# A change to a kernel

A Trainium2 kernel in Tile. Each change is traced through the code before it is run; then its result is given, and at the end why.

## The inputs

From the reference program:

~~~python
D_MODEL = 1024
BATCH = 1
SEQ = 512
DEPTH = 1
PLE_DIM = 256
RMS_EPS = 1e-6
ROPE_THETA = 10000.0
RET_HEADS = 8
RET_DK = D_MODEL // RET_HEADS
RET_DV = 2 * RET_DK
RET_CHUNK = 128
RET_QK_W = RET_HEADS * RET_DK
RET_V_W = RET_HEADS * RET_DV
NSA_HEADS = 16
NSA_GROUPS = 2
NSA_HPG = NSA_HEADS // NSA_GROUPS
NSA_DH = 64
NSA_Q_W = NSA_HEADS * NSA_DH
NSA_KV_W = NSA_GROUPS * NSA_DH
NSA_GATE_W = 3 * NSA_HEADS
CMP_LEN = 32
CMP_STRIDE = 16
CMP_HIDDEN = 256
SEL_BLOCK = 64
SEL_TOPN = 8
WINDOW = 512
NSA_QBLOCK = 64
FORCE_SCORE = 1e6
NEG_INF = -1e30
MLP_HIDDEN = 4 * D_MODEL
IN_SPLITS = [RET_QK_W, RET_QK_W, RET_V_W, RET_V_W, NSA_Q_W] + [NSA_KV_W] * 6 + [NSA_GATE_W]
D_IN = sum(IN_SPLITS)
kernel_name = "hybrid_retention_nsa_gated_block"
_drawn_inputs = setup_inputs
def setup_inputs(seed: int = 0) -> dict:
    key = jax.random.key(seed)
    ks = jax.random.split(key, 24)
    nrm = lambda k, shape, fan_in: jax.random.normal(k, shape, jnp.float32) * (fan_in ** -0.5)
    gain = lambda k, shape: 1.0 + 0.02 * jax.random.normal(k, shape, jnp.float32)
    L = DEPTH
    offs = jax.random.randint(ks[2], (BATCH, 1), 0, 1024, dtype=jnp.int32)
    return {
        "x": jax.random.normal(ks[0], (BATCH, SEQ, D_MODEL), jnp.float32),
        "p": jax.random.normal(ks[1], (DEPTH, BATCH, SEQ, PLE_DIM), jnp.float32),
        "positions": offs + jnp.arange(SEQ, dtype=jnp.int32)[None, :],
        "norm_mix_g": gain(ks[3], (L, D_MODEL)),
        "w_in": nrm(ks[4], (L, D_MODEL, D_IN), D_MODEL),
        "ret_gn_g": gain(ks[5], (L, RET_V_W)),
        "w_ret_o": nrm(ks[6], (L, RET_V_W, D_MODEL), RET_V_W),
        "cmp_pe_k": 0.1 * jax.random.normal(ks[7], (L, CMP_LEN, NSA_DH), jnp.float32),
        "cmp_k_w1": nrm(ks[8], (L, CMP_LEN * NSA_DH, CMP_HIDDEN), CMP_LEN * NSA_DH),
        "cmp_k_w2": nrm(ks[9], (L, CMP_HIDDEN, NSA_DH), CMP_HIDDEN),
        "cmp_pe_v": 0.1 * jax.random.normal(ks[10], (L, CMP_LEN, NSA_DH), jnp.float32),
        "cmp_v_w1": nrm(ks[11], (L, CMP_LEN * NSA_DH, CMP_HIDDEN), CMP_LEN * NSA_DH),
        "cmp_v_w2": nrm(ks[12], (L, CMP_HIDDEN, NSA_DH), CMP_HIDDEN),
        "w_nsa_o": nrm(ks[13], (L, NSA_Q_W, D_MODEL), NSA_Q_W),
        "w_merge_gate": nrm(ks[14], (L, D_MODEL, 2 * D_MODEL), D_MODEL),
        "w_out": nrm(ks[15], (L, D_MODEL, D_MODEL), D_MODEL),
        "norm_mlp_g": gain(ks[16], (L, D_MODEL)),
        "w_mlp_up": nrm(ks[17], (L, D_MODEL, MLP_HIDDEN), D_MODEL),
        "w_mlp_down": nrm(ks[18], (L, MLP_HIDDEN, D_MODEL), MLP_HIDDEN),
        "norm_ple_g": gain(ks[19], (L, D_MODEL)),
        "w_ple_gate": nrm(ks[20], (L, D_MODEL, D_MODEL), D_MODEL),
        "w_ple_proj": nrm(ks[21], (L, PLE_DIM, D_MODEL), PLE_DIM),
        "norm_final_g": gain(ks[22], (D_MODEL,)),
    }
def setup_inputs(seed=0):
    import zlib
    import numpy as np
    out = dict(_drawn_inputs(seed))
    spreads = {}
    factors = {'norm_mix_g': 4.362,
     'ret_gn_g': 8.0,
     'cmp_pe_k': 22.559,
     'cmp_pe_v': 30.16,
     'norm_mlp_g': 12.611,
     'norm_ple_g': 200.0,
     'norm_final_g': 22.487,
     'w_ple_gate': 21.688,
     'p': 8.0,
     'w_ple_proj': 8.0}
    for name, (base, spread) in spreads.items():
        noise = np.random.default_rng([zlib.crc32(name.encode()), seed]).standard_normal(out[name].shape)
        drawn = base * np.exp(spread * noise) if base else spread * noise
        out[name] = __import__('jax').numpy.asarray(drawn.astype(out[name].dtype))
    for name, factor in factors.items():
        out[name] = (out[name] * factor).astype(out[name].dtype)
    return out
~~~

## The kernel

This version passes the check below. Parts that the changes do not touch are left out, as marked.

~~~python
from contextlib import ExitStack
import numpy as np
import concourse.bass as bass
import concourse.tile as tile
from concourse import mybir
F32 = mybir.dt.float32
F32R = mybir.dt.float32r
I32 = mybir.dt.int32
AF = mybir.ActivationFunctionType
ALU = mybir.AluOpType
AX = mybir.AxisListType
PSUM = bass.MemoryType.PSUM
P = 128
S = 512
D = 1024
KT = D // P
NH = 8
NQ = 4
EPS = 1e-6
NEG = -1e30
GELU_C = 0.7978845608028654
MAGIC = 1.5 * 2.0**23
MAGIC_HI = 1.5 * 2.0**33
TWO_PI_1 = 6.28125
TWO_PI_2 = 0.00193500518798828125
TWO_PI_3 = 6.283185307179586 - TWO_PI_1 - TWO_PI_2
HALF_SHUFFLE = [(j + 16) % 32 for j in range(32)]
C_ID, C_CADD, C_C01 = 0, 128, 256
C_INVR, C_SGNR, C_INVN, C_SGNN = 288, 289, 291, 292
C_COLS = 294
G_MIX, G_MLP, G_PLE, G_GN = 0, 8, 16, 24
class Piece:
    def __init__(self, src, n=1024, width=512, keep=None, mark=0):
        self.src, self.n, self.width = src, n, width
# ... lines 35 to 40 stand in the diff
                w = self.n // len(self.src)
                sp.dma_start(self.raw[:, i * w : (i + 1) * w], x)
        else:
            sp.dma_start(self.raw, self.src)
    def parts(self, c0=0, c1=None):
        return [(self, i) for i in range(c0 // self.width, -(-(c1 or self.n) // self.width))] if self.width else [(self, 0)]
    def cols(self, c0, c1):
        i = c0 // self.width
        c = slice(c0 - i * self.width, c1 - i * self.width)
        return self.hi[i][:, c], self.lo[i][:, c]
class Item:
    def __init__(self, cost, pe=None, post=None, parts=(), look=None, apart=False, eager=False):
        self.cost, self.pe, self.post, self.parts = cost, pe, post, tuple(parts)
        self.apart = apart
        self.eager = eager
        self.look = (4 - len(self.parts) if self.parts else 0) if look is None else look
def weave(a, b):
    ta, tb = sum(i.cost for i in a) or 1, sum(i.cost for i in b) or 1
    out, ca, cb = [], 0.0, 0.0
    a, b = list(a), list(b)
    while a or b:
        if not b or (a and ca / ta <= cb / tb):
            ca += a[0].cost
            out.append(a.pop(0))
        else:
            cb += b[0].cost
            out.append(b.pop(0))
    return out
class Op:
    def __init__(self, eng, cost, fn, deps=(), prio=0.0, take=(), give=()):
        self.eng, self.cost, self.fn, self.deps, self.prio = eng, cost, fn, [d for d in deps if d], prio
        self.take, self.give = tuple(take), tuple(give)
        self.end = None
def arrange(ops, rings):
# ... lines 75 to 77 left out
    slot, out = {}, []
    ops = list(ops)
    while ops:
        best = None
        for i, op in enumerate(ops):
            t, ok = free[op.eng], True
            for d in op.deps:
                if d.end is None:
# ... lines 86 to 90 left out
            for tag in op.take:
                k = len(ring[tag]) - rings[tag]
                if k >= 0:
                    if ring[tag][k] is None:
# ... lines 95 to 97 left out
            if ok and (best is None or (t, op.prio) < best[:2]):
                best = t, op.prio, i
        t, _, i = best
# ... lines 101 to 112 left out
def _layer_kernel(ctx, tc, a, out):
    nc = tc.nc
    pe, act, dve, pool, sp = nc.tensor, nc.scalar, nc.vector, nc.gpsimd, nc.sync
    ctx.enter_context(tc.manual_schedule())
    open_pools = {}
    P_ = {}
    def open_(name, **kw):
        g = tc.tile_pool(name=name, reuse_waits="tile", **kw)
        P_[name] = g.__enter__()
        open_pools[name] = g
        return P_[name]
    def close(*names):
        for n in names:
            open_pools.pop(n).__exit__(None, None, None)
    const = open_("const", bufs=1)
    wp = open_("wp", bufs=2)
    sm = open_("sm", bufs=2)
    dram = open_("dram", bufs=1, space=bass.MemoryType.DRAM)
    psp = open_("psp", bufs=1, space=PSUM)
    def bank(tag, shape=(P, S)):
        return psp.tile(list(shape), F32, tag=tag, name="ps_" + tag, bufs={"s": 2, "t": 2}.get(tag, 1))
    psp.tile([P, 2 * S], F32, tag="s", name="ps_s", bufs=2)
    order, pieces_ = [], []
    deferred = []
    done, issued = set(), [0]
    def issue(p):
        if p.keep:
            if p.raw is None:
                p.raw = P_[p.keep].tile([P, p.n], F32, name=f"raw_{p.keep}_{p.mark}")
                p.load(sp)
        elif p.raw is None:
            assert pieces_[issued[0]] is p
            issued[0] += 1
            p.raw = wp.tile([P, p.n], F32, tag="raw", name="raw", bufs=3)
            p.load(sp)
    def split(n, low=True, eng=dve):
        split_part(*order[n], low, eng)
# ... lines 150 to 155 stand in the diff
            return
        issue(p)
        if not p.width:
            return
        c = slice(i * p.width, min((i + 1) * p.width, p.n))
        if i not in p.hi:
            p.hi[i] = part_tile(p, i, c, "hi")
            act.activation(p.hi[i], p.raw[:, c], AF.Copy)
        if low and i not in p.lo:
            p.lo[i] = part_tile(p, i, c, "lo")
            eng.tensor_tensor(p.lo[i], p.raw[:, c], p.hi[i].bitcast(F32), op=ALU.subtract)
            if c.stop == p.n and not p.keep:
                used(p)
    def used(p):
        done.add(p)
        while issued[0] < len(pieces_) and (issued[0] < 3 or pieces_[issued[0] - 3] in done):
            issue(pieces_[issued[0]])
    def defer(fn):
        deferred.append(fn)
    def run(items):
        for it in items:
            order.extend(it.parts)
        for p, _ in order:
            if p not in pieces_ and not p.keep:
                pieces_.append(p)
        n = 0
        for it in items:
            for _ in it.parts:
                if not it.apart:
                    split(n, eng=pool if order[n][1] in order[n][0].other else dve)
                n += 1
            if it.pe:
                it.pe()
            for p, _ in it.parts:
                if not p.width and not p.keep:
                    used(p)
            if it.post and it.eager:
                it.post()
            ahead, j = it.look, n
            while ahead and j < len(order) and (order[j][0].raw is not None or order[j][0].keep):
                ahead -= bool(order[j][0].width)
                split(j, ahead > 0, pool if order[j][1] in order[j][0].other else dve)
                j += 1
            if it.pe and it.cost > 0.25:
                for fn in [deferred.pop(0) for _ in range(len(deferred))]:
                    fn()
            if it.post and not it.eager:
                it.post()
    def mm3(ps, sh, sl, mh, ml, first, last, again=False):
        pe.matmul(ps, sh, mh, start=first, stop=False, skip_group_check=again)
        pe.matmul(ps, sh, ml, start=False, stop=False, skip_group_check=again)
        pe.matmul(ps, sl, mh, start=False, stop=last, skip_group_check=again)
    def dense(tag, pieces, xs, post, nsub=2, off=0):
        st = {}
        get, nk = xs
        mats = [(pieces[(k + off) // 8], (k + off) % 8 * P, k) for k in range(nk)]
        its, seen = [], set()
        for part in np.array_split(np.arange(nk), nsub):
            mine = [mats[i] for i in part]
            new = []
            for p, c, _ in mine:
                for q in p.parts(c, c + P):
# ... lines 218 to 220 left out
            def go(mine=mine):
# ... lines 222 to 224 left out
                for p, c, k in mine:
                    mm3(st["ps"], *p.cols(c, c + P), *x[k], k == 0, k == nk - 1)
            fin = (lambda: post(st["ps"])) if part[-1] == nk - 1 else None
            its.append(Item(0.65 * len(mine), go, fin, new))
        return its
    def rsqrt(v, n, tag, eng=dve):
# ... lines 231 to 235 left out
        def then(o, x, c, op, z):
            if eng is pool:
# ... lines 238 to 250 left out
    def parts(pool_, t, tag, name, late=False, **kw):
        hi = pool_.tile(list(t.shape), F32R, tag=tag + "h", name=name + "h", **kw)
        lo = pool_.tile(list(t.shape), F32R, tag=tag + "l", name=name + "l", **kw)
        act.activation(hi, t, AF.Copy)
        low = lambda: dve.tensor_tensor(lo, t, hi.bitcast(F32), op=ALU.subtract)
        if late:
            defer(low)
        else:
            low()
        return hi, lo
    T = {"blk": {}}
# ... lines 262 to 269 left out
    pp_dram = dram.tile([P, NQ, D], F32, name="pp_dram")
    wb, sums = {}, {}
    for name in ("w_mlp_up", "w_mlp_down"):
        wb[name] = a[name].rearrange("(q i) k (j c) -> i j q k c", i=2, j=2)
        sums[name] = {x: dram.tile([16, P, S], F32, name=f"{x}_{name}") for x in ("s1", "s2", "s3", "s4")}
    def sum_steps(chunks):
        copies, adds = [], {}
        for c, (name, q0) in enumerate(chunks):
            q = slice(q0, q0 + 2)
            w = lambda i, j: wb[name][i, j, q].rearrange("q k c -> k q c")
            t = {x: v[q].rearrange("q k c -> k q c") for x, v in sums[name].items()}
# ... lines 281 to 284 left out
    def token_rstd(accs, tag, where="t"):
        def sums():
            ps = bank(where)
            for t in range(NQ):
                for i, acc in enumerate(accs):
                    pe.matmul(ps[:, 2 * t : 2 * t + 2], T[acc][:, t * P : (t + 1) * P], ones[:, 0:2], start=i == 0, stop=i == len(accs) - 1)
            T["ss"] = ps
        def after():
            v = sm.tile([P, NQ], F32, tag=tag + "v", name="v")
            dve.tensor_scalar(v, T["ss"][:, 0 : 2 * NQ].rearrange("p (t o) -> p t o", o=2)[:, :, 0], 1.0 / D, EPS, op0=ALU.mult, op1=ALU.add)
            T[tag] = rsqrt(v, NQ, tag)
        return Item(0.3, sums, after)
    def over_partitions(tag, dst, where="t"):
        def go():
# ... lines 299 to 301 left out
        return Item(0.9, go, lambda: act.activation(dst(), T["bc"], AF.Copy))
    items = []
    add = items.append
    def tables():
        H = S // 2
        def angles():
            ang, kk, kh = T["tb"] = [*(P_["n1"].tile([P, S], F32, name=f"tb{i}") for i in range(2)), P_["nx"].tile([P, S], F32, tag="nr1", name="tb2")]
            dve.tensor_copy(kk[:, 0:H], T["pos_i"])
            for i, ci in enumerate((C_INVN, C_INVR)):
                dve.tensor_scalar_mul(ang[:, i * H : (i + 1) * H], kk[:, 0:H], cst[:, ci : ci + 1])
# ... lines 312 to 326 left out
        def ends(n, name, cs, o):
            ang, kk, _ = T["tb"]
            s_ = slice(n * H, n * H + H)
            r_ = slice(64 * o, 64 * o + 64)
            for i in range(2):
                x_ = slice(64 * i, 64 * i + 64)
                c_ = slice(H * i, H * i + H)
                act.activation(T["sin_" + name][r_, c_], ang[x_, s_], AF.Sin, scale=cst[x_, cs + o : cs + o + 1])
                act.activation(T["cos_" + name][r_, c_], kk[x_, s_], AF.Sin, bias=half_pi[x_], scale=-1.0)
# ... lines 336 to 338 left out
    def load_positions(t):
        for i in range(2):
            sp.dma_start(t[64 * i : 64 * i + 64], a["positions"][:, i * (S // 2) : (i + 1) * (S // 2)].broadcast_to([64, S // 2]))
# ... lines 342 to 345 left out
    def start():
# ... lines 347 to 362 left out
        for k in range(2):
            sp.dma_start(pT[:, k, :], a["pT"][:, k, :])
            if k == 0:
                issue(w_pp[0])
        for k in range(0, KT, 2):
            sp.dma_start(xT[:, k : k + 2, :], a["xT"][:, k : k + 2, :])
        issue(w_pp[1])
        sp.dma_start(cst, a["consts"])
        sp.dma_start(gains, a["gains"])
# ... lines 372 to 376 left out
        for k in range(2):
            T["p"].append(parts(ap, pT[:, k, :], f"p{k}", "p"))
            split_part(w_pp[0], k)
        T["acc"] = ap.tile([P, S], F32, name="acc")
# ... lines 381 to 385 left out
    def square_x(k):
        sq = T["acc"] if k == 0 else P_["a0"].tile([P, S], F32, tag="sq", name="sq", bufs=2)
        act.activation(sq, T["xT"][:, k, :], AF.Square)
        if k:
            dve.tensor_tensor(T["acc"], T["acc"], sq, op=ALU.add)
    add(Item(0, start))
    for nh in range(2):
        for t in range(NQ):
            def go(nh=nh, t=t):
# ... lines 395 to 397 left out
                for k in range(2):
                    mm3(T["pp"], T["p"][k][0][:, q], T["p"][k][1][:, q], *w.cols(k * S, (k + 1) * S), k == 0, k == 1)
            def post(nh=nh, t=t):
# ... lines 401 to 408 left out
                else:
                    act.activation(sb, T["pp"], AF.Copy, scale=0.5)
                sp.dma_start(pp_dram[:, t, nh * S : (nh + 1) * S], sb)
            early = {(0, 0): w_pp[0].parts(), (0, 2): w_pp[1].parts(), (1, 1): [(w_nv[0], 0), (w_nv[0], 1)]}
            add(Item(1.3, go, post, early.get((nh, t), ()), 0))
            if (nh, t) == (0, 3):
                bc = over_partitions("n0", lambda: T["rb"])
                add(token_rstd(("acc", "acc_b"), "n0"))
            elif (nh, t) == (1, 1):
                add(bc)
    def make_h(k):
        if k < KT:
            t = T["ht", k] = P_["a0"].tile([P, S], F32, tag="ht", name="ht", bufs=3)
            dve.scalar_tensor_tensor(t, T["xT"][:, k, :], gains[:, G_MIX + k : G_MIX + k + 1], T["rb"], op0=ALU.mult, op1=ALU.mult)
            act.activation(T["h"][k][0], t, AF.Copy)
# ... lines 424 to 427 left out
    def round_consts():
        act.activation(ident_r, ident, AF.Copy)
        act.activation(mask_r, T["mask"], AF.Copy)
    def rope_nsa(ps, scale=1.0, add=True):
# ... lines 432 to 434 left out
        dve.scalar_tensor_tensor(t1, ps, scale, T["cos_n"], op0=ALU.mult, op1=ALU.mult)
        dve.scalar_tensor_tensor(t2, t2, scale, T["sin_n"], op0=ALU.mult, op1=ALU.mult)
# ... lines 437 to 440 left out
    def post_nv():
        vcat = T["vcat"]
        for t in range(NQ):
            pv = T["nv"][t]
            vv = pv[:, 0:256].rearrange("p (r g d) -> p r g d", r=2, g=2)
            act.activation(vcat[:, :, :, t, 0:64], vv, AF.Copy)
            act.activation(gate[:, t, :], pv[:, 256:NV], AF.Tanh, scale=0.5)
            dve.tensor_tensor(vcat[:, :, :, t, 64:128], vv, vcat[:, :, :, t, 0:64].bitcast(F32), op=ALU.subtract)
        dve.tensor_scalar(gate, gate, 0.5, 0.5, op0=ALU.mult, op1=ALU.add)
    for k in range(KT):
        add(Item(0, None, lambda k=k: make_h(k + 2) if k + 2 <= KT else None))
        def go(k=k):
            if k == 0:
                T["nv"] = [bank(x, (P, NV)) for x in ("d", "v", "s", "s")]
            w = w_nv[k // 3].cols(k % 3 * NV, (k % 3 + 1) * NV)
# ... lines 456 to 458 left out
        add(Item(1.5, go, post_nv if k == KT - 1 else None, w_nv[k // 3].parts(k % 3 * NV, (k % 3 + 1) * NV) if k > 1 else (), 2))
    def cmp_start():
# ... lines 461 to 464 left out
        sp.dma_start(T["pes"], a["cmp_pe"])
        sp.dma_start(T["w2"], a["cmp_w2"])
        T["mask"] = n1.tile([P, 256], F32, tag="gl1", name="mask")
        sp.dma_start(T["mask"], a["mask"])
# ... lines 469 to 474 left out
    def load_cmp(i, c):
        p = w_cmp[i][c]
        p.raw = T["o_ret"][:, 2 * c : 2 * c + 2, :].rearrange("p a b -> p (a b)")
        sp.dma_start(p.raw, p.src)
# ... lines 479 to 490 left out
    def post_vc(ps):
        for g in range(2):
            r_ = slice(64 * g, 64 * g + 64)
            act.activation(T["dup"][1][0:64, g, :], ps[r_], AF.Copy)
            act.activation(T["dup"][1][64:128, g, 0 : S - 1], ps[r_, 1:], AF.Copy)
# ... lines 496 to 498 left out
    def take_kc(t1):
        for g in range(2):
            r_ = slice(64 * g, 64 * g + 64)
            act.activation(T["dup"][0][0:64, g, :], t1[r_], AF.Copy)
            act.activation(T["dup"][0][64:128, g, 0 : S - 1], t1[r_, 1:], AF.Copy)
    def post_key(br):
# ... lines 505 to 507 left out
        def take(t1):
            for g in range(2):
# ... lines 510 to 514 left out
                act.activation(d1[r_], src, AF.Copy)
                act.activation(d1[o_], src, AF.Copy)
# ... lines 517 to 523 left out
    def compress(i):
        w1 = w_cmp[i]
        st = {}
        its = []
        for c2 in range(2):
            def go(c2=c2):
                if c2 == 0:
                    st["pc"] = bank("st"[i])
                for c in (2 * c2, 2 * c2 + 1):
                    for j in range(4):
                        jj = 4 * c + j
                        r0 = 64 * (j % 2)
                        pe.matmul(st["pc"][r0 : r0 + 62, 0:256], T["blk"][i][:, jj, 0:62], w1[c].raw[:, j * 256 : (j + 1) * 256], start=jj < 2, stop=jj >= 14)
            def post(c2=c2):
# ... lines 538 to 543 left out
                pc = st["pcs"] = n1.tile([64, 256], F32, tag="pcs", name="pcs")
                act.activation(pc[0:62], st["pc"][64:126, 0:256], AF.Copy)
                dve.tensor_tensor(pc[0:62], pc[0:62], st["pc"][0:62, 0:256], op=ALU.add)
                pc = pc[0:62]
                sq = st["sq"] = n1.tile([64, 256], F32, tag="gl1", name="gl1")
                act.activation(sq[0:62], pc, AF.Square)
                dve.tensor_scalar(sq[0:62], sq[0:62], 0.044715, 1.0, op0=ALU.mult, op1=ALU.add)
                dve.tensor_tensor(sq[0:62], sq[0:62], pc, op=ALU.mult)
            its.append(Item(1.8, go, post, w1[2 * c2].parts() + w1[2 * c2 + 1].parts(), eager=True))
        def gelu():
            sq = st["sq"]
            gl = st["gl"] = P_["n1"].tile([64, 256], F32, tag="gl2", name="gl2")
            act.activation(sq[0:62], sq[0:62], AF.Tanh, scale=GELU_C)
# ... lines 557 to 576 left out
        def store():
            p2 = st["p2"]
            if i == 0:
                for g in range(2):
                    k1, k2 = T["kc1"][g], T["kc2"][g]
                    c = slice(31 * g, 31 * g + 31)
                    act.activation(k1[:, 0:31], p2[:, 0, c], AF.Copy, scale=0.0625)
                    dve.scalar_tensor_tensor(k2[:, 0:31], p2[:, 0, c], 0.0625, k1[:, 0:31].bitcast(F32), op0=ALU.mult, op1=ALU.subtract)
                    act.activation(k1[:, 31:32], ones[:, 0:1], AF.Copy, scale=0.0)
                    act.activation(k2[:, 31:32], ones[:, 0:1], AF.Copy, scale=0.0)
            else:
                vcmp = T["vcmp"]
                act.activation(vcmp.rearrange("p g c -> p (g c)"), cst[:, 0:256], AF.Copy, scale=0.0)
                act.activation(vcmp[0:31, :, 0:64], p2[0:31], AF.Copy, scale=0.5)
                dve.scalar_tensor_tensor(vcmp[0:31, :, 64:128], p2[0:31], 0.5, vcmp[0:31, :, 0:64].bitcast(F32), op0=ALU.mult, op1=ALU.subtract)
                act.activation(vcmp[32:64], vcmp[0:32].bitcast(F32), AF.Copy)
# ... lines 593 to 599 left out
    R = [dict() for _ in range(NH)]
    def rope_ret(h, which):
        def post(ps):
# ... lines 603 to 610 left out
            R[h][which] = parts(rw, t1, "r" + which, "r" + which, late=True)
        return post
    def head_dense(h):
        its = []
# ... lines 615 to 617 left out
        for e in range(2):
            def post_g(ps, e=e):
                th = P_["rw"].tile([P, S], F32, tag="t3", name="th")
                act.activation(th, ps, AF.Tanh, scale=0.5)
# ... lines 622 to 624 left out
        def post_v():
            vh = P_["rw"].tile([P, NQ, 256], F32R, tag="vh", name="vh")
            vl = P_["rw"].tile([P, NQ, 256], F32R, tag="vl", name="vl")
            for i in range(2):
                act.activation(vh[:, 2 * i : 2 * i + 2, :], R[h]["pv"][i], AF.Copy)
# ... lines 630 to 635 left out
        for k2 in range(4):
            def go(k2=k2):
                if k2 == 0:
                    R[h]["pv"] = [bank("d", (P, 2, 256)), bank("v", (P, 2, 256))]
                if k2 == 2:
                    R[h]["dec"] = P_["rw"].tile([P, S], F32, tag="dec", name="dec")
                    sp.dma_start(R[h]["dec"], a["decay"][h])
                for t in range(NQ):
                    q = slice(t * P, (t + 1) * P)
                    for k in (2 * k2, 2 * k2 + 1):
                        w = wv[k // 4].cols(k % 4 * 256, (k % 4 + 1) * 256)
                        mm3(R[h]["pv"][t // 2][:, t % 2, :], T["h"][k][0][:, q], T["h"][k][1][:, q], *w, k == 0 and t % 2 == 0, k == KT - 1 and t % 2 == 1)
            its.append(Item(2.6, go, post_v if k2 == 3 else None, [(wv[k2 // 2], k2 % 2)]))
# ... lines 649 to 651 left out
    def head_core(h):
        r = R[h]
        r["in"] = []
        its = []
        def inner(m2):
            def go():
                r["pi"] = [bank("t"), bank("t")]
                for i in range(2):
                    mb = 2 * m2 + i
# ... lines 661 to 663 left out
            def post():
                for i in range(2):
                    mb = 2 * m2 + i
# ... lines 667 to 669 left out
                    r["in"].append(parts(P_["rw"], t[:, :n], f"in{mb}", "in", late=True))
            return Item(0.8, go, post)
        its += [inner(0), inner(1)]
        def go():
# ... lines 674 to 691 left out
            on = r["on"] = P_["rw"].tile([P, NQ, 256], F32, tag="on", name="on")
# ... lines 693 to 696 left out
        its.append(Item(3.3, go, post))
# ... lines 698 to 702 left out
        def gated():
            r["ret"] = []
            for e in range(2):
# ... lines 706 to 710 left out
                act.activation(hi, t, AF.Copy, scale=0.5)
                defer(lambda lo=lo, hi=hi, t=t: dve.scalar_tensor_tensor(lo, t, 0.5, hi.bitcast(F32), op0=ALU.mult, op1=ALU.subtract))
                r["ret"].append((hi, lo))
        its.append(Item(0.9, turn, gated, eager=h == NH - 1))
        return its
    def ret_out(pr):
        its = []
        for n2 in range(KT // 2):
            p = Piece(a["w_ret_o"][pr, n2])
            for i in range(2):
                n = 2 * n2 + i
                def post(ps, n=n):
                    o = T["o_ret"][:, n, :]
                    if pr == 0:
                        act.activation(o, ps, AF.Copy)
# ... lines 726 to 729 left out
    def mixed(dense_items, core_items, at=(2, 4, 5, 8)):
        o, core, n = [], dict(zip(at, core_items)), 0
        for it in dense_items:
            o.append(it)
            if it.cost > 2:
# ... lines 735 to 744 left out
    items += [vc[0], tb[0], vc[1], Item(0, lambda: close("a0")), Item(0, ret_start), tb[1], v0[0], tb[2], v0[1], tb[3], v0[2], tb[4], b1[0]]
    items += [v0[3], tb[5], b1[1], Item(0, None, round_consts), kc[0], tb[6], kc[1], tb[7], ks[0], c1[0], ks[1], kw[0], c1[1], kw[1], c1[2], b0[0]]
    items += [sil0, g0[0], b0[1], g0[1], c1[3], g0[2], c0[0], g0[3], c1[4], c0[1], qk0[0], c0[2], qk0[1], c0[3], qk0[2], qk0[3], c0[4]]
# ... lines 748 to 753 left out
    def among(its, steps):
        o, n = [], 0
        for i, it in enumerate(its):
            o.append(it)
# ... lines 758 to 761 left out
    for h in range(1, NH):
        its = among(mixed(head_dense(h), head_core(h - 1)), folds_[len(folds_) * (h - 1) // 6 : len(folds_) * h // 6])
        if h == 1:
            its.append(Item(0, lambda: close("n1")))
        items += its
        if h % 2 == 0:
            items += ret_out(h // 2 - 1)
    q_cat = [None] * 4
    def q_rope(quad, pr, ps):
# ... lines 771 to 775 left out
        def hi():
            if pr == 0:
                q_cat[quad] = P_["q"].tile([P, 4, S], F32R, tag="q", name="qcat")
            for o in range(2):
                r_ = slice(64 * o, 64 * o + 64)
                act.activation(q_cat[quad][r_, 2 * pr + o, :], st["t"][r_], AF.Copy)
# ... lines 782 to 796 left out
    items += mixed(sum((q_items(i, "dvdt"[i]) for i in range(4)), []), head_core(NH - 1), (2, 3, 4, 7))
    add(Item(0, lambda: close("rw")))
    items += ret_out(3)
    def att_start():
# ... lines 801 to 806 left out
        act.activation(T["pch"][64:128], T["h"][0][0][64:128].bitcast(F32), AF.Copy, scale=0.0)
    add(Item(0, att_start))
    class Unit:
# ... lines 810 to 826 left out
        def scores(self, j):
            qc = q_cat[self.quad]
            k1, k2 = T["kc1"][self.g], T["kc2"][self.g]
            if j == 0:
                self.begin()
                if self.qt == 3:
                    self.pc = bank("t", (P, 4, 32))
                    for i in range(4):
                        pe.matmul(self.pc[:, i, :], qc[:, i, self.qs], k1[:, 0:32], start=True, stop=False)
                        pe.matmul(self.pc[:, i, :], qc[:, i, self.qs], k2[:, 0:32], start=False, stop=True)
# ... lines 837 to 847 left out
        def maxima(self, j):
# ... lines 849 to 852 left out
            elif j == 0:
                dve.tensor_tensor(self.sc, self.pc, cadd.unsqueeze(1).broadcast_to([P, 4, 32]), op=ALU.add)
# ... lines 855 to 881 left out
        def scale(self, i):
# ... lines 883 to 889 left out
        def high_c(self):
            act.activation(T["pch"][0:32], self.ptc[0:32], AF.Copy)
# ... lines 892 to 901 left out
        def high(self, i):
            hi = P_["aw"].tile([P, S], F32R, tag="pth", name="pth", bufs=2)
            act.activation(hi, self.t[i], AF.Copy)
# ... lines 905 to 915 left out
        def take_low(self):
            self.ol = P_["aw"].tile([64, S], F32, tag="ol", name="ol")
            act.activation(self.ol, self.po[64:128], AF.Copy)
# ... lines 919 to 924 left out
        def ops(self, index, q_ready, before):
# ... lines 926 to 931 left out
            cols = sum(hi - lo for lo, hi, _ in self.spans)
            tag = f"pr{qt}"
            s, mx, ex = [], [], []
            for j in range(4):
                first = j == 0
                s.append(op("pe", cols / 1200 + 0.11 + 0.85 * (first and qt == 3), lambda j=j: self.scores(j), q_ready + s[-1:],
                            take=["s"] + [tag] * first + ["t"] * (first and qt == 3)))
                mx.append(op("dve", 0.07 + self.nk / 480 + (0.1 if qt < 3 else 0.2 * first), lambda j=j: self.maxima(j), s[-1:],
                             give=[("t", s[0])] * (first and qt == 3)))
# ... lines 941 to 945 left out
            scale = [op("pool", 1.0, lambda i=i: self.scale(i), [gated]) for i in range(nb)]
# ... lines 947 to 950 left out
            first, t = last, tc_
            for i in range(nb):
                t = op("pe", 0.44, lambda i=i: self.turn(i), [scale[i], t], take=["t"], give=[(tag, s[0])] * (i == nb - 1))
# ... lines 954 to 957 left out
            op("dve", 0.67, self.take_sum, [low], give=[("ol", low), ("v", first)])
            return out, s, t
    def fill_ops(p, prio, post):
# ... lines 961 to 971 left out
        for k, it in enumerate(dense("d", [p], hs, lambda ps: st.update(ps=ps), 8)):
            i = k // 4
            last = op("pe", 0.65, it, [los[i], last], take=["d"] * (k == 0), give=[("hi", his[i]), ("lo", los[i])] * (k % 4 == 3))
            if k == 0:
                first = last
        post(op, lambda: st["ps"], last, first)
        return out
    def gate_ret(n, prio):
        o = lambda: T["o_ret"][:, n, :]
        def post(op, ps, last, first):
            th = op("act", 0.48, lambda: act.activation(ps(), ps(), AF.Tanh, scale=0.5), [last])
            op("dve", 0.66, lambda: dve.scalar_tensor_tensor(o(), ps(), 1.0, o(), op0=ALU.add, op1=ALU.mult), [th], give=[("d", first)])
        return fill_ops(Piece(a["w_merge_gate"][n]), prio, post)
    th = {}
    def gate_nsa(n, prio):
        def tanh(ps):
            th[n] = P_["th"].tile([P, S], F32, tag="th", name="th")
            act.activation(th[n], ps(), AF.Tanh, scale=0.5)
        def post(op, ps, last, first):
            op("act", 0.48, lambda: tanh(ps), [last], give=[("d", first)])
# ... lines 992 to 994 left out
    def q_fill(i, prio):
        quad, pr = i // 2, i % 2
        def post(op, ps, last, first):
            rope, both, hi, lo = q_rope(quad, pr, ps)
            r = op("dve", 2.0, rope, [last], take=["nr"], give=[("d", first)])
# ... lines 1000 to 1017 left out
    for quad, s_ in scored.items():
# ... lines 1019 to 1024 left out
    for i, op in enumerate(ops):
        if i % every == every - 1 and copies2:
            add(Item(0, copies2.pop(0)))
        if isinstance(op.fn, Item):
            op.fn.apart, op.fn.look, op.fn.cost = True, 0, 0
# ... lines 1030 to 1032 left out
        if i == len(ops) - 12:
            add(Item(0, look=2))
    assert not copies2
    adds2 = sum(adds2, [])
    merge_at = len(items)
# ... lines 1038 to 1050 left out
    def nsa_parts(quad):
        for p in range(2):
            T["nsa_p"].append(parts(P_["np"], T["nsa"][quad][:, p, :], f"n{quad}{p}", "np"))
    def gate_items(n):
        def post(ps):
            th[n] = P_["mw"].tile([P, S], F32, tag="th", name="th", bufs=3 + 2)
            act.activation(th[n], ps, AF.Tanh, scale=0.5)
        return dense(next_bank(), [Piece(a["w_merge_gate"][8 + n])], hs, post)
    def merge_items(n):
        def post_m(ps):
# ... lines 1061 to 1065 left out
            act.activation(hi, t, AF.Copy, scale=0.5)
# ... lines 1067 to 1069 left out
    for q, it in enumerate(gate_items(3) + gate_items(3 + 1)):
        items += [it, Item(0, None, lambda q=q: nsa_parts(q))]
    for n in range(KT):
        items += merge_items(n)
        if n + 3 + 2 < KT:
            items += gate_items(n + 3 + 2)
    def out_start():
# ... lines 1077 to 1086 left out
        open_("ew", bufs=2, side="right")
    add(Item(0, out_start))
    SEVEN = ("x00", "x10", "x11", "t1", "t2", "t3", "t4")
    def seventh(x, k, of="gt"):
        i = SEVEN.index(x)
        hi, lo = T[of][i // 2, k]
        c = slice(i % 2 * (S // 2), i % 2 * (S // 2) + S // 2)
        return hi[:, c], lo[:, c]
    def taken(x, k, v, sign=1.0, of="gt"):
        hi, lo = seventh(x, k, of)
        act.activation(hi, v, AF.Copy, scale=sign)
# ... lines 1098 to 1101 left out
    def combined(n, g):
        x = T["x1"][n]
        H = S // 2
        k = n % 4
        if n < 4:
            t = T["gf32"][k] = P_["gp"].tile([P, S], F32, name=f"gf{k}")
            act.activation(t, x, AF.Copy, scale=gains[:, g + n : g + n + 1])
            taken("x00", k, t[:, :H])
            def differ():
                d = T["gd", k] = P_["gp"].tile([P, H], F32, name=f"gd{k}")
                dve.tensor_tensor(d, t[:, :H], t[:, H:], op=ALU.subtract)
# ... lines 1113 to 1115 left out
        t = P_["ew"].tile([P, S], F32, tag="t1", name="gf")
        act.activation(t, x, AF.Copy, scale=gains[:, g + n : g + n + 1])
        t0, d = T["gf32"][k], T["gd", k]
        taken("x10", k, t[:, :H])
        taken("x11", k, t[:, H:])
        pool.tensor_tensor(d, d, t[:, H:], op=ALU.add)
        pool.tensor_tensor(t0[:, H:], t[:, H:], t0[:, H:], op=ALU.subtract)
        pool.tensor_tensor(t0[:, :H], d, t[:, :H], op=ALU.subtract)
        def rest():
            taken("t2", k, d, -1.0)
            taken("t3", k, t0[:, H:])
            taken("t4", k, t0[:, :H])
        defer(rest)
    def gained(n, g, acc, mlp=False):
# ... lines 1130 to 1132 left out
        else:
            hi, lo = T["gx"][n]
            gc = gains[:, g + n : g + n + 1]
            act.activation(hi, x, AF.Copy, scale=gc)
            dve.scalar_tensor_tensor(lo, x, gc, hi.bitcast(F32), op0=ALU.mult, op1=ALU.subtract)
        if n == 0:
            T[acc] = P_["ew"].tile([P, S], F32, tag="acc" if mlp else "acc2", name="acc", bufs=2 if mlp else 1)
            act.activation(T[acc], x, AF.Square)
        else:
            sq = P_["ew"].tile([P, S], F32, tag="sq" if mlp else "sq2", name="sq", bufs=2 if mlp else 1)
            act.activation(sq, x, AF.Square)
            dve.tensor_tensor(T[acc], T[acc], sq, op=ALU.add)
    for n in range(KT):
        def load_x(n=n):
            T["xs", n] = P_["ew"].tile([P, S], F32, tag="xs", name="xs")
            sp.dma_start(T["xs", n], a["xT"][:, n, :])
        def post_x(ps, n=n):
            dve.tensor_tensor(T["x1"][n], ps, T["xs", n], op=ALU.add)
            defer(lambda: gained(n, G_MLP, "acc1", True))
        add(Item(0, load_x))
        items += dense(next_bank(), [Piece(a["w_out"][n])], (lambda: ms, KT), post_x)
    H = S // 2
    class Pair:
        def __init__(self, name, q):
            self.q = q
            w, t = wb[name], sums[name]
            self.w = {"m1": w[0, 0, q], "m2": w[0, 1, q], "p4": w[1, 1, q], "p5": t["s1"][q], "p6": t["s2"][q], "p7": t["s3"][q], "p3": t["s4"][q]}
        def product(self, name, piece, col):
            ps_, x, first = {"p5": ("b", "t1", True), "m1": ("a", "x00", True), "m2": ("c", "x10", True), "p6": ("a", "t2", False), "p3": ("b", "x11", False),
                             "p7": ("a", "t3", False), "p4": ("a", "t4", False)}[name]
            def go():
                if first:
                    tag = {"a": "dv"[self.q % 2], "b": "t", "c": "s"}[ps_]
                    setattr(self, ps_, bank(tag, (P, H)))
# ... lines 1167 to 1173 stand in the diff
        def after_m1(self):
            self.s = P_["ew"].tile([P, S], F32, tag="xs", name="s12")
            act.activation(self.s[:, :H], self.a, AF.Copy)
        def after_m2(self):
            self.r0 = P_["ew"].tile([P, S], F32, tag="t1", name="r0")
            dve.tensor_tensor(self.r0[:, :H], self.c, self.s[:, :H], op=ALU.add)
        def after_p6(self):
            act.activation(self.s[:, H:], self.a, AF.Copy)
        def after_p3(self):
            dve.tensor_tensor(self.r0[:, H:], self.b, self.s[:, H:], op=ALU.add)
            self.row0()
        def after_p7(self):
            self.r1 = P_["ew"].tile([P, S], F32, tag="acc", name="r1")
            dve.tensor_tensor(self.r1[:, H:], self.a, self.s5, op=ALU.add)
            self.half1()
        def after_p4(self):
            self.row1()
    class Up(Pair):
        of = "gt"
        def row0(self):
            k, r0 = self.q % 4, self.r0
            d = self.d = P_["ew"].tile([P, H], F32, tag="hd", name="hd", bufs=3)
            if k == 0:
                hid_start()
            dve.scalar_tensor_tensor(r0, r0, 0.0, r0, op0=ALU.max, op1=ALU.mult)
            pool.tensor_tensor(d, r0[:, :H], r0[:, H:], op=ALU.subtract)
            taken("x00", k, r0[:, :H], of="ht")
            defer(lambda: taken("t1", k, d, of="ht"))
        def half1(self):
            n = self.r1[:, H:]
            dve.scalar_tensor_tensor(n, n, 0.0, n, op0=ALU.min, op1=ALU.mult)
# ... lines 1205 to 1211 stand in the diff
            pool.tensor_tensor(d2, d, r1[:, H:], op=ALU.add)
            pool.tensor_tensor(r0[:, H:], r1[:, H:], r0[:, H:], op=ALU.subtract)
            pool.tensor_tensor(r0[:, :H], d2, r1[:, :H], op=ALU.subtract)
            def rest():
                taken("t2", k, d2, -1.0, "ht")
                taken("t3", k, r0[:, H:], of="ht")
                taken("t4", k, r0[:, :H], of="ht")
            defer(rest)
    def hid_start():
        T["ht"] = {(i, k): [P_["hid"].tile([P, S if i < 3 else H], F32R, tag=f"h{x}{i}{k}", name="ht") for x in "hl"] for k in range(4) for i in range(4)}
    class Down(Pair):
        of = "ht"
        def added(self, n, r, op):
            dve.tensor_tensor(r, r, T["rb2"], op=ALU.mult)
            x = T["x1"][n]
            dve.tensor_tensor(x, x, r, op=op)
            if self.q // 4 == NQ - 1:
                defer(lambda: gained(n, G_PLE, "acc2"))
        def row0(self):
            self.added(2 * (self.q % 4), self.r0, ALU.add)
        def half1(self):
            pass
        def row1(self):
            act.activation(self.r1[:, :H], self.a, AF.Copy)
            self.added(2 * (self.q % 4) + 1, self.r1, ALU.subtract)
    def seven(kind, name, qt):
        qs = [kind(name, 4 * qt + i) for i in range(4)]
        order_ = [("p5", 0), ("m1", 0), ("p5", 1), ("m1", 1), ("m2", 0)] if kind is Up else [("m1", 0), ("p5", 0), ("m1", 1), ("p5", 1), ("m2", 0)]
        for i in range(2):
            order_ += [("p6", i)] + [("m1", i + 1)] * (i > 0) + [("p3", i), ("p7", i), ("p5", i + 2), ("m2", i + 1), ("p4", i)]
        order_ += [("p6", 2), ("m1", 3), ("p3", 2), ("m2", 3), ("p7", 2), ("p6", 3), ("p4", 2), ("p7", 3), ("p3", 3), ("p4", 3)]
        assert len(set(order_)) == len(order_) == 28
# ... lines 1244 to 1250 stand in the diff
        it = over_partitions("n1", lambda: T["rb2"], "s")
        it.post = lambda: act.activation(T["rb2"], T["bc"], AF.Square)
        return it
    def mlp_start():
        close("gp", "mp", "oret")
        fp = open_("fp", bufs=1)
        T["gf"] = fp.tile([P, D], F32, name="gf")
        T["ss2"] = fp.tile([P, NQ, 3], F32, name="ss2")
        open_("hid", bufs=1)
    def load_pp():
        xp = P_["xp"]
        free = [f"gt{x}{i}{k}" for k in (2, 3) for i in range(4) for x in "hl"]
        T["gx"] = [tuple(xp.tile([P, S], F32R, tag=f"gt{x}{i % 4}{i // 4}", name="gx") for x in "hl") for i in range(KT)]
        T["x2"] = [xp.tile([P, S], F32R, tag=free[i], name="x2t").bitcast(F32) for i in range(8)]
        T["pp8"] = [xp.tile([P, S], F32R, tag=free[8 + i], name="ppx").bitcast(F32) for i in range(8)]
        for i in range(8):
            sp.dma_start(T["pp8"][i], pp_dram[:, i // 2, i % 2 * S : i % 2 * S + S])
        sp.dma_start(T["gf"], a["norm_final_g"].broadcast_to([P, D]))
    def x2(t, c0, c1):
        i = c0 // S
        return T["x2"][2 * t + i][:, c0 - i * S : c1 - i * S]
    def pp(t, c0, c1):
# ... lines 1273 to 1278 stand in the diff
    items += seven(Up, "w_mlp_up", 1)
    items[merge_at:] = among(items[merge_at:], adds2)
    items += seven(Down, "w_mlp_down", 1)
    for qt in (2, 3):
        items += seven(Up, "w_mlp_up", qt)
        if qt == 3:
            add(Item(0, load_pp))
        items += seven(Down, "w_mlp_down", qt)
    def ple_start():
        close("hid")
        open_("fw", bufs=1)
        for p in w_pg[1]:
            issue(p)
    add(Item(0, ple_start))
    def turn_x(t, f2):
        f = slice(f2 * S, (f2 + 1) * S)
        def go():
            T["xt"] = bank("t")
            for k in range(4):
                pe.transpose(T["xt"][:, k * P : (k + 1) * P], T["x1"][4 * f2 + k][:, t * P : (t + 1) * P], ident)
        return Item(0.44, go, lambda: dve.tensor_tensor(x2(t, f.start, f.stop), T["xt"], pp(t, f.start, f.stop), op=ALU.add))
    def rhalf():
        T["rh"] = sm.tile([P, NQ], F32, tag="rh", name="rh")
        dve.tensor_scalar_mul(T["rh"], T["n2"], 0.5)
    pw = {}
    def finish(t, c0, c1, ps, col, gained_=True):
        f = slice(c0, c1)
        x = lambda: x2(t, c0, c1)
        st = {}
        def gate_():
            st["th"] = P_["ew"].tile([P, S], F32, tag="t1", name="pth")
            act.activation(st["th"][:, : c1 - c0], ps(), AF.Tanh, scale=T["rh"][:, t : t + 1])
        def take():
            th = st["th"][:, : c1 - c0]
            dve.tensor_tensor(th, th, pp(t, c0, c1), op=ALU.mult)
            dve.tensor_tensor(x(), x(), th, op=ALU.add)
        def square():
            sq = P_["ew"].tile([P, S], F32, tag="sq", name="sq")
            act.activation(sq[:, : c1 - c0], x(), AF.Square, accum_out=T["ss2"][:, t, col : col + 1])
            if gained_:
                pool.tensor_tensor(x(), x(), T["gf"][:, f], op=ALU.mult)
        return gate_, take, square
    def deliver(t, cols):
        st = {}
        def factors():
            ss = T["ss2"][:, t, :]
            v = sm.tile([P, 1], F32, tag="fv", name="fv")
            dve.tensor_scalar(v, ss[:, 0:1], 1.0 / D, EPS, op0=ALU.mult, op1=ALU.add)
            for c in range(1, cols):
                dve.scalar_tensor_tensor(v, ss[:, c : c + 1], 1.0 / D, v, op0=ALU.mult, op1=ALU.add)
# ... lines 1329 to 1345 stand in the diff
        kk = k % 2
        w = w_pg[nh][k // 2].cols(kk * S + c0, kk * S + c1)
        mm3(ps[:, : c1 - c0], T["gx"][k][0][:, t * P : (t + 1) * P], T["gx"][k][1][:, t * P : (t + 1) * P], *w, k == 0, k == KT - 1)
    first = []
    for k in range(KT):
        for t in range(NQ):
            def go(k=k, t=t):
                if k == t == 0:
                    for i, x in enumerate(("d", "v", "s", "s")):
                        pw[0, i] = bank(x)
                ple(0, t, k, pw[0, t])
            first.append(Item(0.65, go, None, [(w_pg[0][k // 2], k % 2)] if t == 0 else ()))
            if k > 1 and t % 2:
                first.append(Item(0.0, None, lambda i=2 * (k - 2) + t // 2: split_part(w_pg[1][i // 2], i % 2, True, pool)) if 2 * (k - 2) + t // 2 < 8 else Item(0))
    turns = [turn_x(t, f2) for f2 in range(2) for t in range(NQ)]
    items += weave(first[:16], turns[:4])
    items += [token_rstd(("acc2",), "n2"), Item(0, None, rhalf)]
    items += weave(first[16:], turns[4:])
    behind = []
    f_ = [finish(t, 0, S, lambda t=t: pw[0, t], 0) for t in range(NQ)]
    behind.append(f_[0][0])
    for t in range(NQ):
        behind.extend([*(f_[t + 1][:1] if t + 1 < NQ else ()), *f_[t][1:]])
    banks = iter("ttdvs")
    scaled = []
    for t in range(NQ):
        for c0, c1 in ([(0, S)] if t < NQ - 1 else [(0, S // 2), (S // 2, S)]):
            for k2 in range(4):
                def go(t=t, c0=c0, c1=c1, k2=k2):
                    if k2 == 0:
                        pw[1, t, c0] = bank(next(banks))
                    for k in (2 * k2, 2 * k2 + 1):
                        ple(1, t, k, pw[1, t, c0], c0, c1)
                add(Item(1.3, go))
                for _ in range(2):
# ... lines 1381 to 1391 left out
    items += [Item(0, None, f) for f in [*behind, *scaled]]
    run(items)
    close("fw", "fp", "ew", "xp", "psp", "dram", "sm", "wp", "const")
def _tiles(w):
    k, n = w.shape
    return w.reshape(k // D, KT, P, n // P, P).transpose(0, 3, 2, 1, 4).reshape(k // D, n // P, P, KT * P)
# ... lines 1398 to 1423 left out
def layout(x, p, positions, norm_mix_g, w_in, ret_gn_g, w_ret_o, cmp_pe_k, cmp_k_w1, cmp_k_w2, cmp_pe_v, cmp_v_w1, cmp_v_w2,
# ... lines 1425 to 1427 left out
    col = np.cumsum([0, 1024, 1024, 2048, 2048, 1024] + [128] * 6 + [48])
    rq, rk, rv, rg, nq, kc, vc, ksl, vsl, kw, vw, ng = (w[:, s:e] for s, e in zip(col[:-1], col[1:]))
    perm = np.concatenate([np.arange(0, 16), np.arange(32, 48), np.arange(16, 32), np.arange(48, 64)])
    def rot(v):
        return v.reshape(D, -1, 64)[:, :, perm].reshape(D, -1)
    def cols(v):
# ... lines 1434 to 1443 left out
    return {
# ... lines 1445 to 1447 left out
        "gains": np.concatenate([cols(norm_mix_g[0]), cols(norm_mlp_g[0]), cols(norm_ple_g[0]), cols(ret_gn_g[0])], 1),
# ... lines 1449 to 1464 left out
        "w_mlp_down": _tiles(w_mlp_down[0]).reshape(NQ * KT, P, NQ, 2, P).transpose(0, 1, 3, 2, 4).reshape(NQ * KT, P, D),
        "w_ple_gate": _wide(w_ple_gate[0], S, 2),
        "norm_final_g": norm_final_g.reshape(1, D),
    }
def kernel(**inputs):
# ... lines 1470 to 1473 left out
    for name, v in layout(**{k: np.asarray(v) for k, v in inputs.items()}).items():
# ... lines 1475 to 1477 left out
    out = nc.dram_tensor("out_0_dram", (S, D), F32, kind="ExternalOutput").ap()
# ... lines 1479 to 1481 left out
    return r.results[0]["out_0_dram"].reshape(1, S, D)
~~~

## The check

Each version is built for the chip and then run in the instruction-level simulator with its race detector on. The run must end, and the outputs must be finite and agree with the reference within bounds. A version can fail by a data race, a semaphore race, a deadlock, NaN or inf, wrong values, a read of memory that it has not written, or a refusal by the build. The simulator fills memory that was never written with NaN and refuses most reads of bytes that still belong to an earlier tile. Tile gives a tile its slot at its first write; tiles of one tag take their slots in the order in which the code first writes them, while other ready work may be reordered; a deadlock over slots is found when the kernel is built.

## Change 1, to the kernel above

~~~diff
--- before.py
+++ after.py
@@ -35,6 +35,7 @@
         self.keep, self.mark = keep, mark
         self.raw, self.hi, self.lo = None, {}, {}
         self.other = ()
+        self.first = None
     def load(self, sp):
         if isinstance(self.src, list):
             for i, x in enumerate(self.src):
@@ -150,6 +151,8 @@
     def part_tile(p, i, c, tag):
         if p.keep:
             return P_[p.keep].tile([P, c.stop - c.start], F32R, name=f"{tag}_{p.keep}_{p.mark}_{i}")
+        if p.first is not None and (p.first + i) % 6 > 3:
+            return P_["ew"].tile([P, c.stop - c.start], F32R, tag=tag, name=tag, bufs=2)
         return wp.tile([P, c.stop - c.start], F32R, tag=tag, name=tag, bufs=4)
     def split_part(p, i, low=True, eng=dve):
         if not p.width and p.keep:
@@ -1167,7 +1170,7 @@
                 ps = getattr(self, ps_)
                 for k in range(4):
                     mm3(ps, *piece.cols(col + k * P, col + k * P + P), *seventh(x, k, self.of), first and k == 0, k == 3, not first)
-            return Item(1.4, go, getattr(self, "after_" + name), piece.parts(col, col + S))
+            return Item(1.4, go, getattr(self, "after_" + name), piece.parts(col, col + S), 5)
         def after_p5(self):
             self.s5 = P_["ew"].tile([P, H], F32, tag="sq", name="s5")
             act.activation(self.s5, self.b, AF.Copy)
@@ -1205,7 +1208,7 @@
             taken("x11", self.q % 4, n, of="ht")
         def row1(self):
             k, d, r0, r1 = self.q % 4, self.d, self.r0, self.r1
-            dve.tensor_copy(r1[:, :H], self.a)
+            act.activation(r1[:, :H], self.a, AF.Copy)
             dve.scalar_tensor_tensor(r1[:, :H], r1[:, :H], 0.0, r1[:, :H], op0=ALU.min, op1=ALU.mult)
             taken("x10", k, r1[:, :H], of="ht")
             d2 = P_["ew"].tile([P, H], F32, tag="hd", name="hd", bufs=3)
@@ -1244,7 +1247,8 @@
         out_ = []
         for i in range(0, 28, 2):
             pc = Piece([qs[q].w[x] for x, q in order_[i : i + 2]])
-            pc.other = {c for c in range(2) if order_[i + c][0] in ("m2",)}
+            pc.first, T["part"] = T["part"], T["part"] + 2
+            pc.other = {c for c in range(2) if order_[i + c][0] in ("m2", "p3")}
             out_ += [qs[q].product(x, pc, c * S) for c, (x, q) in enumerate(order_[i : i + 2])]
         return out_
     def over_squared():
@@ -1273,6 +1277,7 @@
         i = c0 // S
         return T["pp8"][2 * t + i][:, c0 - i * S : c1 - i * S]
     add(Item(0, mlp_start))
+    T["part"] = 0
     u0 = seven(Up, "w_mlp_up", 0)
     items += u0[:8] + [token_rstd(("acc1",), "n1", "s")] + u0[8:14] + [over_squared()] + u0[14:]
     items += seven(Down, "w_mlp_down", 0)
@@ -1329,17 +1334,21 @@
             st["r"] = rsqrt(v, 1, "fn")
         def scaled():
             r = st["r"]
-            o = P_["fw"].tile([P, D], F32, tag="o", name="o", bufs=4)
+            if t < 2:
+                o = P_["fw"].tile([P, D], F32, tag="o", name="o", bufs=2)
+                o0, o1 = (o[:, i * S : i * S + S] for i in range(2))
+            else:
+                o0, o1 = (P_["ew"].tile([P, S], F32, tag=("xs", "acc")[t - 2], name="o") for _ in range(2))
             rows = slice(t * P, (t + 1) * P)
-            act.activation(o[:, 0:S], x2(t, 0, S), AF.Copy, scale=r[:, 0:1])
-            (act if cols == 3 else sp).dma_start(out[rows, 0:S], o[:, 0:S])
+            act.activation(o0, x2(t, 0, S), AF.Copy, scale=r[:, 0:1])
+            (act if cols == 3 else sp).dma_start(out[rows, 0:S], o0)
             if cols == 3:
                 c = S + S // 2
-                dve.tensor_scalar_mul(o[:, S:c], x2(t, S, c), r[:, 0:1])
-                dve.scalar_tensor_tensor(o[:, c:], x2(t, c, D), r[:, 0:1], T["gf"][:, c:], op0=ALU.mult, op1=ALU.mult)
+                dve.tensor_scalar_mul(o1[:, : S // 2], x2(t, S, c), r[:, 0:1])
+                dve.scalar_tensor_tensor(o1[:, S // 2 :], x2(t, c, D), r[:, 0:1], T["gf"][:, c:], op0=ALU.mult, op1=ALU.mult)
             else:
-                dve.tensor_scalar_mul(o[:, S:], x2(t, S, D), r[:, 0:1])
-            sp.dma_start(out[rows, S:], o[:, S:])
+                dve.tensor_scalar_mul(o1, x2(t, S, D), r[:, 0:1])
+            sp.dma_start(out[rows, S:], o1)
         return factors, scaled
     w_pg = [[Piece(a["w_ple_gate"][nh, c], keep="fw" if nh else None, mark=c) for c in range(4)] for nh in range(2)]
     def ple(nh, t, k, ps, c0=0, c1=S):
~~~

### Trace

1. The diff, in order.
 - `Piece.__init__` gains `self.first = None`.
 - `part_tile` sends a part with `(p.first + i) % 6 > 3` to `ew` tags `hi`/`lo`, bufs=2. All other unkept parts stay in `wp` tags `hi`/`lo`, bufs=4.
 - `Pair.product` passes `look` = 5; the default for one part was 4 − 1 = 3.
 - `Up.row1` copies `self.a` from PSUM on ScalarE instead of VectorE.
 - `seven` numbers pieces through `T["part"]` and adds `p3` to the low parts done on GpSimd. `T["part"] = 0` precedes the first `seven`.
 - `deliver`: for t < 2, `o` comes from `fw` with bufs=2. For t = 2, 3 two `[P, S]` tiles come from `ew` tags `xs`/`acc`.

2. Space. `ew` gains 2 tags × 2 bufs × 2 KiB = 8 KiB. `fw` loses two 4 KiB slots, 8 KiB. In `fw`, w_pg[1] holds 4 × 4 KiB raw plus 16 parts × 2 KiB = 48 KiB, so `fw` goes from 64 to 56 KiB. `hid` holds 4 × 2 × (3 × 2 + 1) = 56 KiB. The late phases therefore balance. The phase where `ew` opens beside `gp` and `mp` has left-out lines, so no total can be formed there.

3. Operand legality. The `Up.row1` copy reads PSUM on ScalarE and writes fp32 SBUF, which the Trainium skill's PSUM page allows. The GpSimd subtract for `p3` reads `raw` and `hi`, both in SBUF, so GpSimd touches no PSUM. `first` is set on every new piece before any `part_tile` call, because splitting starts in `run`.

4. `deliver`. The two `o` tiles of tag `xs` or `acc` are both written by ScalarE or VectorE before their DMA reads them. Each tag has two slots; `open_("ew", bufs=2, side="right")` gives that. The columns line up: o1 is 512 wide, split 256 and 256 for `cols == 3`. This closes.

5. Are six rotating hi tiles enough for look 5 in mid-phase? Take item m = 10. After its matmuls are emitted, `ahead` runs 5→0 over parts 11..15. Part 15 gets hi only, since `split(j, ahead > 0, ...)` passes low=False. Part 15 has 15 % 6 = 3, so it goes to `wp`; the four `wp` parts up to it are 12, 13, 14, 15, and its slot was that of part 9, whose matmuls were emitted earlier. For m = 11, part 16 (16 % 6 = 4) goes to `ew` and replaces 10, also emitted. Middle trips close.

6. Raw slots. At odd m = 2q+1 the sixth part belongs to piece q+3, which shares a raw slot with q. `used(q)` ran when the low of q's last part was emitted, and only then did `issue` load q+3. That closes.

7. Start of the phase. The last w_out item has one part, look 3: parts 0, 1, 2 join it in four `wp` slots. Item 0 then reaches parts 1..5, with 3 in `wp` and 4, 5 in `ew`. This closes too.

8. End of the phase: does look 5 still have six slots there? Eight calls of `seven` give 8 × 28 = 224 parts, 0..223. 222 % 6 = 0 and 223 % 6 = 1, so both are in `wp`. The next parts in `order` are those of `w_pg[0]`, called w0, w1, ... here; their `first` is None, so all go to `wp`. The `wp` hi sequence is 222, 223, w0, w1, w2, w3, w4 with four slots: w2 replaces 222, w3 replaces 223, w4 replaces w0.

9. Item 221 (`p7`, q%4 = 3) reaches 222, 223, w0, w1, w2. Writing hi of w2 on ScalarE must wait for matmul 222, not yet emitted. Item 222 is `p3` into bank `t`; its hi and low are done, and s5 was read out earlier. PE proceeds, so this wait alone resolves. Item 222 reaches w3, which waits for matmul 223. That matmul writes bank `a` again after `after_p7`'s VectorE read. That read is emitted at item 221 and depends on nothing behind w3. It resolves as well.

10. Item 223 (`p4`, last of Down, q = 15) emits its matmuls, then reaches w0..w4. Is w4 really attempted? It is in the third `w_pg[0]` piece, number 114. `used` for piece 111 issued it when the low of 223 was made, so its `raw` is not None. `ahead` goes 4, 3, 2, 1, 0, so `act.activation(p.hi[i], p.raw[:, c], AF.Copy)` for w4 is emitted here. Its slot holds w0 until all matmuls of `ple(0, t, 0, ...)` for t = 0..3 finish, since w0 is k = 0 for every t.

11. What must those matmuls wait for? At `k == t == 0` the banks are `("d", "v", "s", "s")`. t = 1 first writes tag `v`, bufs=1. Its earlier tile is `self.a` of q = 15, since `"dv"[self.q % 2]` is `v`. The last reader of that tile is `Down.row1`: `act.activation(self.r1[:, :H], self.a, AF.Copy)`, on ScalarE.

12. Where is that read in ScalarE's order? `product` makes the item with eager False, so `run` does lookahead first and `it.post()` after. ScalarE thus has hi(w4), then the row1 copy. The Trainium skill's PSUM page states ScalarE queues are strict FIFO, and the kernel runs under `tc.manual_schedule()`.

13. The chain: hi(w4) waits for PE's w0 matmul at t = 1. That matmul waits for bank `v`. Bank `v` waits for the row1 copy. The row1 copy stands behind hi(w4). This is a closed cycle. With the old look of 3, item 223 reached only w0..w2, and with all parts in `wp` w2's slot was part 222's, already used; so the old code had no such wait.

14. Could the cycle be avoided? Only by ScalarE taking the row1 copy before hi(w4), against the written order; the manual schedule gives no sign of that. `seven` and `run` are printed in the deciding parts, and nothing cuts the look at the last items of Down.

15. Weighing. Arithmetic, operands and the late space balance hold, and the mid-phase rotation is right. The six-slot count does not extend to `w_pg[0]`, which has only four `wp` slots. The cycle at item 223 does not depend on timing, so it should be met first, when the build resolves slots. The forecast is a deadlock over slots; the remaining doubt is whether the scheduler may move the row1 copy forward.

Verdict before the run: it deadlocks (chance of passing: 10 in 100).

### Result

The version deadlocked.

~~~text
DeadlockException: Deadlock detected!
Tile hi_13778 (needed by I-13779, InstActivation from kernel.py::166) is waiting for a slot of tag 'hi' (without tag= or offset=, a tile's tag is its name) of pool 'wp' (bufs=4); all of that tag's slots are held by hi_13698, hi_13715, hi_13736, hi_13759.
Tile ps_v_13801 (needed by I-13818, InstMatmult from kernel.py::208) is waiting for a slot of tag 'v' of pool 'psp' (bufs=1); all of that tag's slots are held by ps_v_13598.
If the tiles on a line above must be live at the same time, raise bufs= for their tag or give some of them another tag.
  line 1488, in kernel: with tile.TileContext(nc) as tc:
~~~

## Trying a fix

Steps 8 to 13 already found this fault. In the message hi_13778 is w4, the four held `hi` tiles hi_13698 to hi_13759 are w0 to w3, and ps_v_13801 is the `ple` bank behind ps_v_13598, `self.a` of q = 15. A repair can fit the last looks to four `wp` slots.

~~~diff
--- before.py
+++ after.py
@@ -1290,4 +1290,6 @@
             add(Item(0, load_pp))
         items += seven(Down, "w_mlp_down", qt)
+    for tail in items[-3:]:
+        tail.look = 4
     def ple_start():
         close("hid")
~~~

Items 221, 222 and 223 now end at w1, w2 and w3, which take the slots of 219, 222 and 223, all with matmuls already emitted. w4 is left to the `ple` items, whose look is 3 as before, after the row1 copy. No tile or byte is added. What remains is a fault that the deadlock hid, in the `ew` tiles in `deliver`. They seem sound, so a pass is likely. Chance of passing: 87 in 100.

The patched version passed the check.

The run bears out the forecast: no deadlock and no fault in space or in `deliver`; the patched version was not run on a chip. The patch cures the fault for the check and gives up one part of lookahead in items 221 to 223. By step 9 only item 223 needs the cut; no run tested it alone. An `eager` post for that item, not tried, would also put the row1 copy first.

## Why change 1 failed

The rule is the printed one: tiles of one tag take their slots in the order in which the code writes them. Under `tc.manual_schedule()` a prefetch may therefore stand ahead of a post on the same engine only if its slot is freed without that post. Before the change `look` 3 protected these lines: part 223's item stopped at w2, whose slot was that of part 222, with its matmuls already emitted.

On a chip. The build stops while the instructions are being ordered, so no program exists and nothing reaches a chip.

The trace in hindsight. Steps 8 to 13 decided it and hold on a recount: parts 222 and 223 have residues 0 and 1, part 223 is `p4` of q = 15, and "dv"[15 % 2] is `v`.

The result settles the doubt of steps 14 and 15: ScalarE's row1 copy was not moved ahead of w4's hi. Step 2 left open a space sum that rests on left-out lines; the patched version builds with the same tiles, so it fits. Step 9's claim that the waits of w2 and w3 resolve agrees with the message, where only the fifth part's hi is refused.

To carry over. When a change deepens lookahead and adds slots for only some tiles of a tag, count slots at the boundary where the next tiles still use the old count. Check there whether a prefetch waits on a matmul whose bank is freed by a post-step emitted later on the prefetching engine.
